# A change to a kernel

A Trainium2 kernel in raw Bass. Each change is traced through the code before it is run; then its result is given, and at the end why.

## The inputs

From the reference program:

~~~python
D_MODEL = 1024
BATCH = 1
SEQ = 1024
DEPTH = 1
DEC_BATCH = 8
DEC_SEQ = 8
PAST_LEN = 2048
PAGE_SIZE = 128
HEAD_DIM = 64
A_WIDTH = D_MODEL // 2
N_HEADS_A = A_WIDTH // HEAD_DIM
IDX_HEADS = 4
IDX_DIM = 64
IDX_SCALE = (IDX_HEADS * IDX_DIM) ** -0.5
ATT_SCALE = HEAD_DIM ** -0.5
TOPK_MAX = 256
Q_BLOCK = 128
REL_BUCKETS = 32
REL_MAX_DIST = 128
HEAD_B = 64
B_WIDTH = D_MODEL // 2
N_HEADS_B = B_WIDTH // HEAD_B
D_DECAY = 64
D_AAA = 64
D_GATE = 128
GN_EPS = 64e-5
D_FF = 4 * D_MODEL
RMS_EPS = 1e-6
RWKV_SPLIT = (B_WIDTH, D_DECAY, B_WIDTH, B_WIDTH, D_AAA, D_GATE)
RWKV_COLS = 3 * B_WIDTH + D_DECAY + D_AAA + D_GATE
RWKV_OFF = 3 * A_WIDTH + IDX_HEADS * IDX_DIM + IDX_DIM + IDX_HEADS
SPLIT_SIZES = (A_WIDTH, A_WIDTH, A_WIDTH, IDX_HEADS * IDX_DIM, IDX_DIM, IDX_HEADS, RWKV_COLS, D_MODEL, D_MODEL)
N_COLS = RWKV_OFF + RWKV_COLS + 2 * D_MODEL
kernel_name = 'hybrid_dsa_rwkv7_gated_step'
~~~

The reference program's inputs, by name, type and shape:

~~~text
x_prompt: float32 [1, 1024, 1024]
x_sample: float32 [8, 8, 1024]
cache_k: float32 [160, 128, 8, 64]
cache_v: float32 [160, 128, 8, 64]
cache_idx_k: float32 [160, 128, 64]
state_wkv: float32 [8, 8, 64, 64]
state_shift: float32 [8, 1024]
page_table: int32 [8, 16]
rel_bias: float32 [32, 8]
norm_mix: float32 [1024]
w_in: float32 [1024, 5700]
rwkv_mu: float32 [1792]
rwkv_w0: float32 [512]
rwkv_w2: float32 [64, 512]
rwkv_a0: float32 [512]
rwkv_a2: float32 [64, 512]
rwkv_g2: float32 [128, 512]
rwkv_k_k: float32 [512]
rwkv_k_a: float32 [512]
rwkv_r_k: float32 [8, 64]
rwkv_ln_w: float32 [512]
rwkv_ln_b: float32 [512]
w_branch_a: float32 [512, 1024]
w_branch_b: float32 [512, 1024]
w_out: float32 [1024, 1024]
norm_mlp: float32 [1024]
w_mlp_in: float32 [1024, 4096]
w_mlp_out: float32 [4096, 1024]
norm_final: float32 [1024]
~~~

## The kernel

This version passes the check below. Parts that the changes do not touch are left out, as marked.

~~~python
import itertools
from contextlib import ExitStack
import concourse.bass as bass
import numpy as np
from concourse import mybir
F32 = mybir.dt.float32
BF16 = mybir.dt.bfloat16
I32 = mybir.dt.int32
ALU = mybir.AluOpType
ACT = mybir.ActivationFunctionType
AX = mybir.AxisListType
ds = bass.ds
D = 1024
KO = D // 128
TP = 1024
NB, ST = 8, 8
TS = NB * ST
NT = TP + TS
NTX = NT + NB
PAST, PAGE = 2048, 128
NPG = PAST // PAGE
# ... lines 22 to 31 left out
B_QI, B_KI, B_R, B_RK, B_RV, B_LO, B_GD, B_Q, B_K, B_V, NBLK = 0, 2, 3, 7, 11, 15, 16, 17, 21, 25, 29
CH = [(0, 384), (384, 384), (768, 320)]
CHX = [(0, 384), (384, 384), (768, 328)]
class Prog:
    def __init__(self, nc, stack):
        self.nc, self.stack = nc, stack
# ... lines 38 to 44 left out
    def sb(self, name, shape, dt=F32, stack=None):
        return (stack or self.stack).enter_context(self.nc.sbuf_tensor(self._name(name), shape, dt))
    def ps(self, name, shape, stack):
        return stack.enter_context(self.nc.psum_tensor(self._name(name), shape, F32))
    def sem(self, name):
        self.sems.append(self.counts.enter_context(self.nc.semaphore(self._name(name))))
        return self.sems[-1]
# ... lines 52 to 70 left out
class Chain:
    def __init__(self, eng, sem):
        self.eng, self.sem, self.n, self.seen = eng, sem, 0, 0
    def mark(self, ins):
        self.n += 1
        ins.then_inc(self.sem, 1)
    def wait(self):
        if self.seen < self.n:
            self.eng.wait_ge(self.sem, self.n)
# ... lines 80 to 83 left out
    def restart(self):
        assert self.seen == self.n, "wait before the loop, and at the end of its body"
        self.eng.sem_clear(self.sem)
# ... lines 87 to 115 left out
NI = TP // 128
SEARCHED = [i for i in range(NI) if (i + 1) * 128 > TOPK]
S_OFF = {i: sum((j + 1) * 128 for j in SEARCHED if j < i) for i in SEARCHED}
S_ALL = sum((i + 1) * 128 for i in SEARCHED)
M_OFF = [sum((j + 1) * 128 for j in range(i)) for i in range(NI + 1)]
NKS = PAST + TS
def load_and_norm(nc, p, x_prompt, x_sample, state_shift, gain, w_in):
    own = ExitStack()
    RING = 4
# ... lines 125 to 137 stand in the diff
    with own, nc.Block() as block:
        @block.sync
        def _(sp):
            for n in range(NI):
                if n >= RING:
                    sp.wait_ge(scaled, n - RING + 1)
                    sp.wait_ge(x_turned, n - RING + 1)
                sp.dma_start(xr[:, n % RING, :], xp[n * 128:n * 128 + 128, :]).then_inc(x_in[n % RING], 16)
# ... lines 146 to 152 left out
            for n, (parts, _, _) in enumerate(projection_blocks(w_in)[0:W_SLOTS]):
                for c0, src in parts:
                    dst = p.w_pr[:, n, :].rearrange("p (k c) -> p k c", k=KO)[:, :, c0:c0 + src.shape[1]]
                    sp.dma_start(dst, src.rearrange("(k p) c -> p k c", p=128)).then_inc(p.w_ready[n], 16)
# ... lines 157 to 166 left out
        def _(pe):
            def turn_h(n):
# ... lines 169 to 171 left out
                for k in range(KO):
                    ins = nc.tensor.transpose(hp[:, n % 2, k * 128:k * 128 + W[n]], hr[0:W[n], n % 2, k * 128:k * 128 + 128],
                                              p.ident[0:W[n], 0:W[n]])
                ins.then_inc(h_turned, 1)
            def turn_x(n):
                r = W[n] if n < NI else TS + NB
                pe.wait_ge(x_in[n % RING], 16 * (n // RING + 1) + (16 if n == NI else 0))
                if n >= 2:
                    pe.wait_ge(x_kept, 2 * n - 2)
# ... lines 181 to 187 left out
                turn_h(n)
        @block.scalar
        def _(act):
            def square(n):
                act.wait_ge(x_in[n % RING], 16 * (n // RING + 1) + (16 if n == NI else 0))
                if n:
                    act.wait_ge(squared, n)
                nc.scalar.activation(sq[0:W[n], :], xr[0:W[n], n % RING, :], ACT.Square,
# ... lines 196 to 211 stand in the diff
                act.wait_ge(squared, n + 1)
                nc.scalar.activation(rt[0:W[n], n:n + 1], ss[0:W[n], n:n + 1], ACT.Sqrt, bias=eps[0:W[n], 0:1],
                                     scale=1.0 / D).then_inc(rooted, 1)
                if n:
# ... lines 216 to 223 stand in the diff
            ch = Chain(dve, chain)
            def scale(n):
                dve.wait_ge(rooted, n + 1)
                ch.done(V.reciprocal(rv[0:W[n], n:n + 1], rt[0:W[n], n:n + 1]))
                if n >= 2:
                    dve.wait_ge(h_turned, n - 1)
                V.tensor_scalar(hr[0:W[n], n % 2, :], xr[0:W[n], n % RING, :], rv[0:W[n], n:n + 1], None, ALU.mult)\
                    .then_inc(scaled, 1)
            def keep_h(n):
                dve.wait_ge(h_turned, n + 1)
                for half in range(2):
                    src = hp[:, n % 2, half * 512:half * 512 + 512].rearrange("p (k t) -> p k t", k=4)[:, :, 0:W[n]]
                    gains = g[:, 4 * half:4 * half + 4].rearrange("p (k o) -> p k o", o=1).to_broadcast([128, 4, W[n]])
                    V.tensor_tensor(p.hT[:, 4 * half:4 * half + 4, n * 128:n * 128 + W[n]], src, gains, ALU.mult)\
# ... lines 238 to 246 left out
def first_of_attention(p):
    rows = [p.shared[:, 4096 + n * NT:4096 + n * NT + NT] for n in range(3)]
    return *rows, p.shared[:, 4096 + 3 * NT:]
# ... lines 250 to 264 left out
def project_score_select(nc, p, w_in, rel_bias, one_hot, idxk_prompt, idxk_sample, cache_idx_k, page_table, shift_prompt,
                         shift_sample, a):
    own = ExitStack()
    def sb(name, shape, dt=F32):
        return p.sb(name, shape, dt, stack=own)
# ... lines 270 to 273 left out
    pages = p.shared.rearrange("p (b c) -> p b c", b=NB)
# ... lines 275 to 278 left out
    flat = p.shared
# ... lines 280 to 290 left out
    with ExitStack() as scoring:
        qi, kw, ki, kt, qw, qws, wd, sct = (p.sb(n, shape, stack=scoring) for n, shape in (
            ("qi", [128, 2, NTX]), ("kw", [68, NTX]), ("ki", [128, NT]),
            ("idx_keys_T", [128, 2, TP]), ("qi_and_weights", [128, 2 * IH, TS]),
# ... lines 295 to 306 left out
    S = {n: p.sem("ps_" + n) for n in names}
    stored = [p.sem(f"ps_stored{s}") for s in range(2)]
    u_in, u_out = ([p.sem(f"ps_u_{n}{s}") for s in range(2)] for n in ("in", "out"))
    page_in = [p.sem(f"ps_page_in{b}") for b in range(NB)]
# ... lines 311 to 318 left out
    BY_ACT = [g for g in range(NPG) if g % 3 == 2]
    BY_SP = [g for g in range(NPG) if g % 3 != 2]
# ... lines 321 to 346 left out
            .then_inc(page_in[b], 16)
    with own, nc.Block() as block:
        @block.sync
        def _(sp):
            def weights():
                for n, (parts, _, _) in list(enumerate(blocks))[SLOTS:]:
                    yield 3 * CHUNK * (n - SLOTS + 1) + 0.2
                    sp.wait_ge(S["made"], 3 * (n - SLOTS + 1))
                    for c0, src in parts:
# ... lines 356 to 369 stand in the diff
                mu = a["rwkv_mu"]
                with nc.allow_non_contiguous_dma(reason="one number per channel"):
                    sp.dma_start(mul[0:64, 0:1], mu[512:576].rearrange("(p o) -> p o", o=1)).then_inc(S["vec_in"], 16)
                    sp.dma_start(mul[64:128, 0:1], mu[1600:1664].rearrange("(p o) -> p o", o=1)).then_inc(S["vec_in"], 16)
                    sp.dma_start(mul[:, 1:2], mu[1664:1792].rearrange("(p o) -> p o", o=1)).then_inc(S["vec_in"], 16)
                yield 12.0
                sp.wait_ge(S["last_kept"], 1)
                sp.dma_start(shift_prompt, last[0:1, :]).then_inc(S["last_out"], 16)
# ... lines 378 to 391 left out
                for h in range(IH):
                    for e in range(2):
                        src = p.proj[B_QI + h // 2, 64 * (h % 2):64 * (h % 2) + 64, TP:NT]
                        sp.dma_start(qw[64 * e:64 * e + 64, h, :], src).then_inc(S["qw_in"], 16)
                    src = p.proj[B_KI, 64 + h:65 + h, TP:NT].to_broadcast([128, TS])
                    sp.dma_start(qw[:, IH + h, :], src).then_inc(S["qw_in"], 16)
                yield PASTS + 1.0
                mu = a["rwkv_mu"]
                with nc.allow_non_contiguous_dma(reason="one number per channel"):
                    for n, src in enumerate((a["rwkv_w0"], a["rwkv_a0"], a["rwkv_k_k"], a["rwkv_k_a"],
                                             a["rwkv_r_k"].rearrange("h d -> (h d)"), a["rwkv_ln_w"], a["rwkv_ln_b"],
                                             mu[0:512], mu[576:1088], mu[1088:1600])):
                        sp.dma_start(p.vec[:, :, n], src.rearrange("(c p) -> p c", p=128)).then_inc(S["vec_in"], 16)
# ... lines 405 to 459 left out
        def _(pool):
# ... lines 461 to 465 left out
            for n, x in enumerate((low, gd)):
                pool.wait_ge(S["kept"], 3 * (4 + n))
                xs, ds_ = (t[:, TP:NT].rearrange("p (b t) -> p b t", b=NB) for t in (x, dif))
                ch.mark(G.tensor_tensor(dif[:, 1:TP], x[:, 0:TP - 1], x[:, 1:TP], ALU.subtract))
# ... lines 470 to 479 left out
        def _(pe):
# ... lines 481 to 507 left out
            def turn_last():
                yield 10.0
                for k in range(KO):
                    ins = nc.tensor.transpose(B[0:1 + NB, 2 + k // 4, (k % 4) * 128:(k % 4) * 128 + 128],
                                              p.hT[:, k, TP - 1:NT:ST], p.ident[:, :])
# ... lines 513 to 525 left out
            def dots_new():
                for u, (i, h, c, n) in enumerate(units):
# ... lines 528 to 536 left out
                    k0 = c if i < NI else TP
# ... lines 538 to 613 left out
        def _(act):
            def keep():
                for n, (_, width, blk) in enumerate(blocks):
                    m_ = n - 5
                    for c, (t0, m) in enumerate(CHX):
# ... lines 619 to 631 left out
                        nc.scalar.copy(dst[:, t0:t0 + m], B[0:width, 6 + q % 2, 0:m]).then_inc(S["kept"], 1)
                    if n in (3, 4):
                        continue
                    act.wait_ge(S["kept"], 3 * n + 3)
                    sem = S["kw_stored"] if n == 0 else S["q_stored"] if n < 3 else stored[m_ % 2]
                    act.dma_start(p.proj[blk, 0:width, :], dst).then_inc(sem, 16)
            def keep_last():
                yield 10.5
# ... lines 640 to 649 stand in the diff
                    yield NEW + ITEM * u + 0.3
                    act.wait_ge(S["dotted"], u + 1)
                    if u == 0:
                        act.wait_ge(S["last_out"], 32)
                    if u >= RING:
                        act.wait_ge(S["added"], u - RING + 1)
                    m = 128 if i < NI else TS
                    nc.scalar.activation(rel[0:m, u % RING, 0:n], B[0:m, u % RING, 0:n], ACT.Relu).then_inc(S["relued"], 1)
            def keep_keys():
                for b in range(NB):
                    for half in range(2):
# ... lines 661 to 664 left out
                        nc.scalar.copy(kt[:, b % 2, half * 512:half * 512 + 512], B[:, half, :]).then_inc(S["kt_made"], 1)
# ... lines 666 to 672 left out
            def keep_pairs():
                for u in range(NPR):
                    for step in BY_ACT2:
                        for c in range(2):
# ... lines 677 to 686 left out
                            nc.scalar.copy(target(u, step, c), product(u, step, c)).then_inc(S["u_act"], 1)
            def count():
                own_tiles = ((128, tiles[-2][2], rank[:, 0:TP], nj - 2), (TS, tiles[-1][2], ties[0:TS, :], nj - 1))
# ... lines 690 to 702 left out
        def _(dve):
# ... lines 704 to 717 left out
            for g in range(3):
# ... lines 719 to 721 left out
                src = B[0:r, g % 2, 0:a * 128].rearrange("p (a c) -> p a c", a=a)[:, :, 0:68]
                V.tensor_copy(kn[0:r, 4 * g:4 * g + a, :], src).then_inc(S["kw_rows"], 1)
# ... lines 724 to 826 left out
            def add_pairs():
                for u in range(NPR):
                    for step in BY_DVE2:
                        for c in range(2):
# ... lines 831 to 833 left out
                            to = target(u, step, c)
                            V.tensor_tensor(to, to, product(u, step, c), ALU.add).then_inc(S["u_dve"], 1)
# ... lines 836 to 866 left out
NC = TP // CK
SERIES, LV = 3, 2
def rwkv_constants():
# ... lines 870 to 877 left out
    half = lambda m: np.concatenate([m[0:64, 0:64], m[0:64, 0:64]], 0)
    eye = np.eye(128, dtype=np.float32)
    parts = {"tri": np.concatenate([half(strict), half(incl)] * 2, 1),
# ... lines 881 to 885 left out
             "lev_s": np.concatenate([m[:, 0:TS] for m in lev[0:3]], 1), "lev0_T": lev[0].T[:, 0:TS].copy()}
    reset = np.ones((128, NT), np.float32)
    reset[:, 0:TP:CK] = 0
    reset[:, TP:NT:ST] = 0
# ... lines 890 to 904 left out
def rwkv(nc, p, a, wkv_prompt, wkv_sample, const_d):
    own = ExitStack()
    w_in = a["w_in"]
    def sb(name, shape, dt=F32):
        return p.sb(name, shape, dt, stack=own)
# ... lines 910 to 931 left out
    aa = p.shared[:, 0:4096].rearrange("p (t a c) -> p t a c", t=2 * NI, a=4)
    xx = sb("X_XT_by_quads", [128, 2, 2, 8, 32])
    x, xt = xx[:, :, 0, :, :], xx[:, :, 1, :, :]
# ... lines 935 to 958 left out
    GB, FB, SB, WXB, EB, TB, YB = 0, 1, 2, 3, 4, 6, 7
# ... lines 960 to 962 left out
    names = ("raw_r", "raw_k", "raw_v", "state_in", "out_p", "out_s", "rw_out", "pe_za", "act_za", "pe_zb", "act_zb", "pe_g",
             "c_ready", "act_exp", "act_sq", "pe_ss", "act_ss", "act_nrm", "k_made", "pe_bon", "bon_done", "tilde",
             "round_made", "gn_mean", "gn_sub", "gn_sq", "gn_var", "gn_kept", "gn_root", "a_made", "a_kept", "n_kept", "h_kept", "p_made", "p_kept",
             "x_made", "x_kept", "shifted", "v_mixed", "xw_kept", "turned", "rows_kept", "av_made", "av_kept", "wx_made", "wx_kept",
# ... lines 967 to 970 left out
    S = {n: p.sem("rw_" + n) for n in names}
    gate_w, h_in = p.w_ready[0:2], p.w_ready[2:4]
    before = [16 * sum(len(parts) for parts, _, _ in projection_blocks(w_in)[0:DIRECT][n::W_SLOTS]) for n in range(W_SLOTS)]
    gate_out = [p.sem(f"rw_gate_out{b}") for b in range(2)]
    WHOLE = {"pe_za": (1, 2, 3), "pe_zb": (4, 5, 3), "pe_ss": (7, 1, 2), "gn_mean": (FB, YB, EB), "gn_var": (FB, YB, EB),
             "pe_g": (SB, WXB, 5), "pe_bon": ()}
    HS = [slice(64 * h, 64 * h + 64) for h in range(2)]
# ... lines 978 to 1020 left out
    with own, nc.Block() as block:
        @block.sync
        def _(sp):
# ... lines 1024 to 1026 left out
            def load_states(i):
                if i:
                    sp.wait_ge(S["out_s"], i * 32)
                for h in range(2):
                    src = a["state_wkv"][:, 2 * i + h, :, :].rearrange("b v k -> v b k")
                    sp.dma_start(sn[:, :, h * 64:h * 64 + 64], src).then_inc(S["state_in"], 16)
# ... lines 1033 to 1062 left out
            def next_rows():
# ... lines 1064 to 1070 left out
                kp = p.shared[:, 0:4096].rearrange("p (s g c) -> p s g c", s=2, g=NPG // 4)
# ... lines 1072 to 1097 left out
        def _(pe):
# ... lines 1099 to 1205 left out
            def hop(i, L, s):
                if s == 0:
                    pe.wait_ge(S["n_kept"], i * 4 + L + 1)
                    by_quad(IB[L], 0, of(xt, L), of(x, L))
                    ins = by_quad(IB[L], 256, of(x, L), of(xt, L))
                elif s == 1:
                    pe.wait_ge(S["h_kept"], i * 4 + L + 1)
                    by_quad(IB[L], 0, of(xt, L), of(x, L))
# ... lines 1214 to 1219 left out
            def level_p(i, L, l):
                if l == 0:
                    pe.wait_ge(S["h_kept"], i * 4 + 2 + L + 1)
                else:
                    pe.wait_ge(S["x_kept"], i * 2 * LV + 2 * (l - 1) + L + 1)
                by_quad(IB[L], 0, diagonal(L), of(x, L)).then_inc(S["p_made"], 1)
            def level_x(i, L, l):
                pe.wait_ge(S["p_kept"], i * 2 * LV + 2 * l + L + 1)
                by_quad(IB[L], 0, of(xt, L), of(pm, L), range(0, 4, 1 if l < LV - 1 else 2))
                by_quad(IB[L], 256, of(pm, L), of(xt, L)).then_inc(S["x_made"], 1)
            def last_p(i, L):
                pe.wait_ge(S["x_kept"], i * 2 * LV + 2 * (LV - 1) + L + 1)
# ... lines 1232 to 1236 left out
            def last_x(i, L):
                pe.wait_ge(S["xw_kept"], i * 16 + 2 * L + 2)
                for n in range(8):
                    for e in range(2):
                        ins = MM(B[Q[2 * e], IB[L], n * 32:n * 32 + 32], pm[Q[2 * e + 1], L, n, :],
                                 xt[Q[2 * e + 1], L, n, :], start=True, stop=True)
                ins.then_inc(S["x_made"], 1)
            def turn(i, t):
# ... lines 1245 to 1256 left out
                for n, src in enumerate((kt[:, tok], bt[:, tok], v[:, tok], ar[:, 0, tok])):
                    ins = nc.tensor.transpose(B[:, TB, n * 128:n * 128 + 128], src, p.ident[:, :])
# ... lines 1259 to 1330 left out
            def sample(i, step):
                kt, bt, ar = kts[i % 2], bts[i % 2], ars[i % 2]
                if step == 0:
                    pe.wait_ge(S["rows_kept"], i * 2 * NI + 2 * NI)
                    pe.wait_ge(S["av_kept"], i * 4 + 4)
                    for n, src in enumerate((kt, bt, v)):
                        ins = nc.tensor.transpose(B[0:TS, TB, n * 128:n * 128 + 128], src[:, TP:NT], p.ident[:, :])
# ... lines 1338 to 1341 left out
                    for h in range(2):
                        for n, left in enumerate((bt, kt)):
                            MM(B[0:TS, SA[h], n * 128:n * 128 + 128].rearrange("p (a c) -> p a c", a=2),
                               left[HS[h], TP:NT], ar[HS[h], :, TP:NT], start=True, stop=True)
                        ins = MM(B[0:TS, SA[h], 256:320], ar[HS[h], 0, TP:NT], bt[HS[h], TP:NT], start=True, stop=True)
# ... lines 1347 to 1370 left out
                elif step == 5:
                    pe.wait_ge(S["ss_kept"], i + 1)
                    pe.wait_ge(S["s_xk"], i * 2 + 2)
                    for h in range(2):
                        MM(B[0:TS, SA[h], :], ar[HS[h], 0, TP:NT], sst[HS[h], :, :].rearrange("p b v -> p (b v)"), start=True,
# ... lines 1376 to 1385 left out
                elif step == 7:
# ... lines 1387 to 1395 left out
                    for b in range(NB):
                        for h in range(2):
                            tok = slice(TP + b * ST, TP + b * ST + ST)
# ... lines 1399 to 1480 left out
        def _(act):
# ... lines 1482 to 1507 left out
            def shifted(x_, to, mu):
                xs_, ts_ = (y_[:, TP:NT].rearrange("p (b t) -> p b t", b=NB) for y_ in (x_, to))
                nc.scalar.mul(to[:, 1:TP], x_[:, 0:TP - 1], mu).then_inc(S["shifted"], 1)
# ... lines 1511 to 1526 left out
            def keys():
                for i in range(HP):
# ... lines 1529 to 1540 left out
                    for c_, (t0, w) in enumerate(CH):
                        yield prelude_at(i, 25.0 + 0.7 * c_, 7.0 + 0.7 * c_)
                        act.wait_ge(S["pe_ss"], i * 3 + c_ + 1)
                        nc.scalar.copy(kn[:, t0:t0 + w], B[:, beside("pe_ss", i)[c_], 0:w]).then_inc(S["act_ss"], 1)
# ... lines 1545 to 1565 left out
            def normalise():
                for i in range(HP):
# ... lines 1568 to 1571 left out
                    for c_, (t0, w) in enumerate(CH):
                        yield norm_at(i, 14.0 + 0.7 * c_)
                        act.wait_ge(S["gn_var"], i * 3 + c_ + 1)
                        nc.scalar.copy(nrm[:, t0:t0 + w], B[:, beside("gn_var", i)[c_], 0:w]).then_inc(S["gn_kept"], 1)
# ... lines 1576 to 1579 left out
            def keep_rows(i, t):
# ... lines 1581 to 1583 left out
                nc.scalar.copy(rows[:, t % 4, :, :].rearrange("p a c -> p (a c)"), B[:, TB, 0:384])\
# ... lines 1585 to 1587 left out
                nc.scalar.copy(wa[:, (t // 2) % 2, 2 * (t % 2):2 * (t % 2) + 2, 64:128],
                               B[:, TB, 384:512].rearrange("p (h c) -> p h c", h=2)).then_inc(S["rows_kept"], 1)
            def keep_values(i, g):
                act.wait_ge(S["av_made"], i * 4 + g + 1)
                src = B[:, TB, 0:256].rearrange("p (j c) -> p j c", j=4)
                nc.scalar.copy(wa[:, g % 2, :, 0:64], src).then_inc(S["av_kept"], 1)
            def keep_hop(i, L, s):
                act.wait_ge(S["p_made"], i * MADE + 2 + 2 * s + L + 1)
                nc.scalar.copy(xx[:, L, :, :, :].rearrange("p a n c -> p (a n c)"), B[:, IB[L], :]).then_inc(S["h_kept"], 1)
            def keep_last_p(i, L):
                act.wait_ge(S["p_made"], i * MADE + MADE - 2 + L + 1)
                for e in range(2):
                    nc.scalar.copy(pm[Q[2 * e + 1], L, :, :],
# ... lines 1601 to 1611 left out
            def keep_inverted(i, g):
# ... lines 1613 to 1615 left out
                nc.scalar.copy(wx[:, g % 2, :, :].rearrange("p j c -> p (j c)"), B[:, WXB, :]).then_inc(S["wx_kept"], 1)
            def keep_y(i, g):
# ... lines 1618 to 1621 left out
                src = B[:, EB:EB + 2, 384:512].rearrange("p e (t c) -> p e t c", t=2)
                nc.scalar.copy(dst, src).then_inc(S["y0_kept"], 1)
            def rounds():
                for i in range(HP):
# ... lines 1626 to 1662 left out
                    nc.scalar.copy(kbv[:, :, :].rearrange("p a c -> p (a c)"), B[0:TS, TB, 0:384]).then_inc(S["s_rows"], 1)
                    yield sample_at(i, 2) + 0.5
                    act.wait_ge(S["ss_turned"], i + 1)
                    nc.scalar.copy(sst[:, :, :].rearrange("p b v -> p (b v)"), B[:, TB, :]).then_inc(S["ss_kept"], 1)
# ... lines 1667 to 1670 left out
                    nc.scalar.copy(so[:, :], B[0:64, SB, 128:256]).then_inc(S["so_kept"], 1)
                    yield sample_at(i, 6) + 0.5
                    act.wait_ge(S["s_um"], i + 1)
                    nc.scalar.copy(us[:, :, :].rearrange("p h v -> p (h v)"), B[0:TS, 4, 256:384]).then_inc(S["s_uk"], 1)
                    yield sample_at(i, 7) + 1.0
                    act.wait_ge(S["s_ym"], i + 1)
                    nc.scalar.copy(y[:, TP:NT], B[:, 5, 0:TS]).then_inc(S["s_yk"], 1)
# ... lines 1678 to 1687 left out
        def _(dve):
# ... lines 1689 to 1695 left out
            def invert_in_place(t, i, at_, sem):
                for n in range(4):
                    yield at_ + 2.0 * n
                    if n == 0:
                        dve.wait_ge(sem, i + 1)
                    cols = t[:, 272 * n:272 * n + 272]
                    ch.mark(V.reciprocal(cols, cols))
            def prelude():
                for i in range(HP):
# ... lines 1705 to 1724 left out
                    ch.mark(V.tensor_copy(fa[:, NC - 1:NC], c[:, TP - 1:TP]))
                    ch.mark(V.tensor_copy(fa[:, NC:NC + NB], c[:, TP + ST - 1:NT:ST]))
# ... lines 1727 to 1781 left out
            def keep_unfolded(i, L):
# ... lines 1783 to 1790 left out
                V.tensor_tensor(ent[:, L, :, :], xt[:, L, :, :], each_chunk(const("eye32")), ALU.add).then_inc(S["n_kept"], 1)
# ... lines 1792 to 1799 left out
            def keep_x(i, L, l):
                dve.wait_ge(S["x_made"], i * (2 * LV + 2) + 2 * l + L + 1)
                if l < LV - 1:
                    to = xx[:, L, :, :, :].rearrange("p a n c -> p (a n c)")
                    V.tensor_tensor(to, to, B[:, IB[L], :], ALU.add).then_inc(S["x_kept"], 1)
                else:
# ... lines 1806 to 1809 left out
                    V.tensor_tensor(xt[:, L, :, :], xt[:, L, :, :], quads(IB[L], 256), ALU.add).then_inc(S["x_kept"], 1)
            def keep_ends(i, g):
                f, ar = fs[i % 2], ars[i % 2]
                dve.wait_ge(S["e_made"], i * 4 + g + 1)
                cs, to = slice(4 * g, 4 * g + 4), slice(4 * (g % 2), 4 * (g % 2) + 4)
# ... lines 1815 to 1819 left out
                V.tensor_tensor(nf[:, to, :].rearrange("p (t e) c -> p e t c", t=2), bank(2), fac, ALU.mult)\
                    .then_inc(S["nf_kept"], 1)
                V.tensor_tensor(mi[:, to, :].rearrange("p (t e) c -> p e t c", t=2), bank(0), eye, ALU.add)\
# ... lines 1823 to 1840 left out
            def sample(i, step):
# ... lines 1842 to 1892 left out
                elif step == 7:
# ... lines 1894 to 1900 left out
                    V.tensor_tensor(y[:, TP:NT], y[:, TP:NT], B[:, 4, 0:TS], ALU.add).then_inc(S["s_ya"], 1)
# ... lines 1902 to 1982 left out
def attention(nc, p, k_prompt, v_prompt, k_sample, v_sample, cache_k, cache_v, page_table):
    own = ExitStack()
    def sb(name, shape, dt=F32):
        return p.sb(name, shape, dt, stack=own)
# ... lines 1987 to 1989 left out
    lg = sb("logits", [128, 4, TP])
# ... lines 1991 to 1996 left out
    NQ, QP = 4, NPG // 4
    W = QP * PAGE
    ids = p.page_ids
    kp = [p.shared[:, n * 2048:n * 2048 + 2048].rearrange("p (g c) -> p g c", g=QP) for n in range(2)]
    kp += [sb("k_pages", [128, QP, HA * DH])]
    vp = sb("v_pages", [128, NPG, HA * DH])
    ktb = sb("k_group_T", [128, 2, HP, W])
# ... lines 2004 to 2014 left out
    R = p.ps("turned_or_scored_ps", [128, 4, 512], own)
    M = p.ps("sample_att_ps", [128, 512], own)
    OS, BK = M[:, 0:128], M[:, 128:256]
# ... lines 2018 to 2028 left out
    S = {n: p.sem("at_" + n) for n in names}
    k_in = [p.sem(f"at_k_in{j}") for j in range(3)]
    v_in = [p.sem(f"at_v_in{j}") for j in range(NQ)]
    HS = [slice(64 * h, 64 * h + 64) for h in range(2)]
# ... lines 2033 to 2041 left out
    with own, nc.Block() as block:
        @block.sync
        def _(sp):
# ... lines 2045 to 2085 left out
            def new_rows():
                for key, dst, blk, name in ((-0.42, qa, B_Q, "new_q"), (0.2, va, B_V, "new_v"), (0.3, ka, B_K, "new_k")):
                    yield key
                    sp.dma_start(dst[:, :, :], p.proj[blk:blk + HP, :, TP:NT].rearrange("c p t -> p c t"))\
# ... lines 2090 to 2127 left out
        def _(pe):
# ... lines 2129 to 2151 left out
            def turn_probs(G, h, g):
                i, t = divmod(G, NI)
                pe.wait_ge(S["exped"], 2 * G + h + 1)
                to = take_turn(i, ("p", t, h, g))
                for j in range(4 * g, min(4 * g + 4, t + 1)):
                    ins = nc.tensor.transpose(to[:, (j % 4) * 128:(j % 4) * 128 + 128],
# ... lines 2158 to 2174 left out
            def prompt():
                for i in range(HP):
                    for m, (name, rows) in enumerate((("v", v), ("k", k))):
                        for g in range(3):
# ... lines 2179 to 2181 left out
                            to = take_turn(i, (name, g))
                            for j in range(4 * g, min(4 * g + 4, NI + 1)):
                                w = 128 if j < NI else TS
                                ins = nc.tensor.transpose(to[0:w, (j % 4) * 128:(j % 4) * 128 + 128],
# ... lines 2186 to 2207 left out
            def turn_keys(b, j, c):
                J = b * NQ + j
# ... lines 2210 to 2213 left out
                to = take(("keys", J, c), S["kt_act" if c % 2 else "kt_dve"], 2 * J + c // 2 + 1)
                for g in range(QP):
                    ins = nc.tensor.transpose(to[:, g * 128:g * 128 + 128], kp[J % 3][:, g, c * 128:c * 128 + 128],
                                              p.ident[:, :])
                ins.then_inc(S["k_turned"], 1)
            def scores(b, j):
                J = b * NQ + j
# ... lines 2221 to 2224 left out
                to = take(("scores", b, j), S["masked"], J + 1)
                for c in range(HP):
                    ins = MM(to[32 * c:32 * c + 32, :], qb[:, b, c, :], ktb[:, J % 2, c, :], start=True, stop=True)
                ins.then_inc(S["scored"], 1)
            def scores_new(b):
                if b == 0:
                    pe.wait_ge(S["new_k"], 16)
                to = take(("new", b), S["masked_new"], b + 1)
                for c in range(HP):
                    ins = MM(to[32 * c:32 * c + 32, 0:TS], qb[:, b, c, :], ka[:, c, :], start=True, stop=True)
                ins.then_inc(S["scored_new"], 1)
            def turn_sample_probs(b, q_):
                pe.wait_ge(S["s_exped"], b + 1)
                to = take(("probs", b, q_), *((S["p_act"], 2 * b + q_ // 2 + 1) if q_ % 2 else
                                              (S["p_dve"], 3 * b + q_ // 2 + 1)))
                if q_ < NQ:
                    for g in range(QP):
                        ins = nc.tensor.transpose(to[:, g * 128:g * 128 + 128],
                                                  ls[:, b % 2, (q_ * QP + g) * 128:(q_ * QP + g) * 128 + 128], p.ident[:, :])
                else:
                    ins = nc.tensor.transpose(to[0:TS, 0:128], ls[:, b % 2, PAST:NKS], p.ident[:, :])
# ... lines 2246 to 2267 left out
            def new_values():
                yield 0.62
                pe.wait_ge(S["new_v"], 16)
                to = take("values", S["vn_made"], 1)
                for c in range(HP):
                    ins = nc.tensor.transpose(to[0:TS, c * 128:c * 128 + 128], va[:, c, :], p.ident[:, :])
# ... lines 2274 to 2300 left out
        def _(act):
            act.dma_start(p.near[:, :, :], bass.AP(p.bias_d.tensor, 127, [[NW - 1, 128], [head, HA], [1, 256]]))\
                .then_inc(S["near_in"], 16)
            def keep_turned(i, key):
                n = i * NTURN + number[key]
                act.wait_ge(S["turned"], n + 1)
                if key[0] in "vk":
# ... lines 2308 to 2313 left out
                    dst, src = rows[0:w, 4 * key[1]:4 * key[1] + a, :], R[0:w, bank[i, key], 0:a * 128]
                    src = src.rearrange("p (a c) -> p a c", a=a)
                else:
# ... lines 2317 to 2322 left out
                    dst, src = pt[:, m % 8, 0:w], R[:, bank[i, key], 0:w]
                nc.scalar.copy(dst, src).then_inc(S["turn_kept"], 1)
# ... lines 2325 to 2331 left out
            def prompt():
                for i in range(HP):
                    for m, name in enumerate("vk"):
                        for g in range(3):
                            yield 2.11 * i + 0.03 * (3 * m + g) + 0.001
                            keep_turned(i, (name, g))
                            if m == 0 and g == 2:
                                if i:
                                    act.wait_ge(S["in_q"], i * 16)
                                nc.scalar.mul(q[:, 0:TP], q[:, 0:TP], SCALE).then_inc(S["scaled"], 1)
# ... lines 2342 to 2354 left out
            def keep_keys():
                for J in range(NB * NQ):
                    b, j = divmod(J, NQ)
                    for c in (1, 3):
# ... lines 2359 to 2362 left out
                        nc.scalar.copy(ktb[:, J % 2, c, :], R[:, bank["keys", J, c], :]).then_inc(S["kt_act"], 1)
            def probs():
# ... lines 2365 to 2367 left out
                nc.scalar.copy(vn[0:TS, :], R[0:TS, bank["values"], :]).then_inc(S["vn_made"], 1)
                for b in range(NB):
# ... lines 2370 to 2373 left out
                    for q_ in (1, 3):
# ... lines 2375 to 2378 left out
                        nc.scalar.copy(pr[:, q_ * QP:q_ * QP + QP, :].rearrange("p g c -> p (g c)"),
# ... lines 2380 to 2388 left out
        def _(dve):
# ... lines 2390 to 2472 left out
            def mask(b, j):
                J = b * NQ + j
# ... lines 2475 to 2481 left out
                if j == NQ - 1:
                    if b == 0:
                        dve.wait_ge(S["bias_in"], 16 * HA)
                    tail = X[:, W - 128:W]
                    ch.done(V.tensor_tensor(tail, tail, p.near_k[:, 0:128], ALU.add))
                V.tensor_tensor_reduce(out=ls[:, s, j * W:j * W + W], in0=X, in1=mk[:, j * W:j * W + W],
# ... lines 2488 to 2509 left out
            def attend():
                for b in range(NB):
# ... lines 2512 to 2532 left out
                    for h in range(2):
                        src = BK[HS[h], :].rearrange("p (c r) -> p c r", c=HP)[:, :, h * ST:h * ST + ST]
                        V.tensor_copy(p.att_t[HS[h], :, TP + b * ST:TP + b * ST + ST], src).then_inc(S["done"], 1)
# ... lines 2536 to 2538 left out
class Halves:
# ... lines 2540 to 2543 left out
    BY_ACT = ("P1", "P5", "P6", "P4")
    BEFORE = {"P2": "P1", "P3": "P6", "P7": "P5"}
    def __init__(self, nc, p, own, tag, kinds, kts):
# ... lines 2547 to 2550 left out
        self.w_in = [p.sem(f"w_in_{tag}{s}") for s in range(self.SLOTS)]
        self.made, self.by_act, self.by_dve = (p.sem(f"{n}_{tag}") for n in ("made", "kept_act", "kept_dve"))
        self.summed = p.sem("summed_" + tag)
        self.chain = p.sem("chain_" + tag)
    def nth_made(self, u, step, c):
        return 14 * u + 2 * self.STEPS.index(step) + c + 1
    def nth_kept(self, u, step, c):
# ... lines 2558 to 2560 left out
        on_act = keep and step in self.BY_ACT
        order = self.BY_ACT if on_act else [s for s in self.STEPS if not keep or s not in self.BY_ACT]
        n = 2 * order.index(step) + c + 1
        return (self.by_act, act + n) if on_act else (self.by_dve, dve + n)
    def load(self, eng, u, src, m1, m2):
# ... lines 2566 to 2568 left out
        k = src.shape[0] // 128
        for n, m in enumerate((m1, m2)):
            eng.dma_start(self.w[:, s, 0:k, 128 * n:128 * n + 128],
                          src[:, m:m + 128].rearrange("(k p) c -> p k c", p=128)).then_inc(self.w_in[s], 16)
# ... lines 2573 to 2584 left out
    def multiply(self, pe, u, right, before=None):
# ... lines 2586 to 2616 left out
    def keep_by_act(self, act, u, rows, steps=BY_ACT):
        for step in steps:
            for c in range(2):
                self.nc.scalar.copy(self.target(step, rows, c), self.out(act, u, step, c)).then_inc(self.by_act, 1)
    def add_by_dve(self, dve, u, step, rows):
        for c in range(2):
# ... lines 2623 to 2625 left out
            to = self.target(step, rows, c)
            self.nc.vector.tensor_tensor(to, to, ps, ALU.add).then_inc(self.by_dve, 1)
# ... lines 2628 to 2631 left out
def merge_and_mlp(nc, p, x1, w_a, w_b, w_out, gain, w_1, w_2):
    own = ExitStack()
# ... lines 2634 to 2654 left out
    rw_in, x_in, g_in, eps_set, a_sums, b_sums, a_gated, m_ready, hm_made, x_sums, squared, sq_added, summed, rooted, \
        rstd, h_ready = (p.sem("mm_" + n) for n in (
            "rw_in", "x_in", "g_in", "eps_set", "a_sums", "b_sums", "a_gated", "m_ready", "hm_made", "x_sums", "squared",
            "sq_added", "summed", "rooted", "rstd", "h_ready"))
    gate_in = [p.sem(f"mm_gate_in{n}") for n in range(2)]
    with own, nc.Block() as block:
        @block.sync
        def _(sp):
            for u in range(2 * H2):
                j = u % H2
                d.load(sp, u, w_a if u < H2 else w_b, j * 128, (j + H2) * 128)
                if u >= 2:
                    if u - 2 < H2:
                        sp.wait_ge(a_gated, u - 1)
                    else:
                        sp.wait_ge(m_ready, 2 * (u - 2 - H2) + 2)
                for n in range(2):
                    sp.dma_start(gate[:, 2 * (u % 2) + n, :], p.gate_d[KO * (u // H2) + j + H2 * n])\
                        .then_inc(gate_in[u % 2], 16)
# ... lines 2674 to 2680 stand in the diff
                        sp.dma_start(g[:, :], gain.rearrange("(k p) -> p k", p=128)).then_inc(g_in, 16)
            for j in range(H2):
                d.load(sp, OUT + j, w_out, j * 128, (j + H2) * 128)
                if j == 2:
                    sp.wait_ge(d.made, 14 * OUT)
                    sp.dma_start(x1[:, KO - 3:KO, :], p.xt_d[KO - 3:KO].rearrange("k p t -> p k t")).then_inc(x_in, 16)
            for r in range(R):
                for j in range(H2):
# ... lines 2689 to 2697 left out
        def _(pe):
            def wants(sem, n, step_, k_):
                def before(step, k):
                    if step == step_ and k == k_:
                        pe.wait_ge(sem, n)
# ... lines 2703 to 2773 left out
        def _(dve):
            V = nc.vector
            ch = Chain(dve, d.chain)
            def half_sums(b, sums, kt, sem):
                b11, b12, b21, b22 = b[:, 0:kt, LO], b[:, 0:kt, HI], b[:, kt:2 * kt, LO], b[:, kt:2 * kt, HI]
                t1, t2, t4 = (sums[:, n, :, :] for n in range(3))
                V.tensor_tensor(t1, b12, b11, ALU.subtract).then_inc(sem, 1)
                dve.wait_ge(sem, 1)
                V.tensor_tensor(t2, b22, t1, ALU.subtract).then_inc(sem, 1)
                V.tensor_tensor(b12, b22, b12, ALU.subtract).then_inc(sem, 1)
                dve.wait_ge(sem, 2)
                V.tensor_tensor(t4, b21, t2, ALU.subtract).then_inc(sem, 1)
# ... lines 2786 to 2881 left out
def norm_rows_out(nc, p, x, gain, y_prompt, y_sample):
    own = ExitStack()
# ... lines 2884 to 2889 left out
    gain_in, eps_set, turned, squared, rooted, chain, kept = (
        p.sem("yo_" + n) for n in ("gain_in", "eps_set", "turned", "squared", "rooted", "chain", "kept"))
    out = [p.sem(f"yo_out{n}") for n in range(4)]
# ... lines 2893 to 2895 left out
    W = [128] * NI + [TS]
    with own, nc.Block() as block:
# ... lines 2898 to 2902 left out
        def _(pe):
            for n in range(N):
                if n >= 4:
                    pe.wait_ge(kept, n - 3)
                for k in range(KO):
                    ins = nc.tensor.transpose(ps[0:W[n], n % 4, k * 128:k * 128 + 128],
                                              x[:, k, n * 128:n * 128 + W[n]], p.ident[:, :])
                ins.then_inc(turned, 1)
        @block.scalar
        def _(act):
            def square(n):
                act.wait_ge(turned, n + 1)
                nc.scalar.activation(sq[0:W[n], n % 2, :], ps[0:W[n], n % 4, :], ACT.Square,
                                     accum_out=ss[0:W[n], n:n + 1]).then_inc(squared, 1)
            square(0)
            act.wait_ge(eps_set, 1)
            for n in range(N):
# ... lines 2920 to 2922 left out
                nc.scalar.activation(rt[0:W[n], n:n + 1], ss[0:W[n], n:n + 1], ACT.Sqrt, bias=eps[0:W[n], 0:1],
                                     scale=1.0 / D).then_inc(rooted, 1)
        @block.vector
        def _(dve):
            ch = Chain(dve, chain)
            dve.wait_ge(gain_in, 16)
            for n in range(N):
                dve.wait_ge(rooted, n + 1)
                ch.done(nc.vector.reciprocal(rv[0:W[n], n:n + 1], rt[0:W[n], n:n + 1]))
                if n >= 4:
                    dve.wait_ge(out[n % 4], 16 * (n // 4))
                nc.vector.scalar_tensor_tensor(out=rows[0:W[n], n % 4, :], in0=ps[0:W[n], n % 4, :],
                                               scalar=rv[0:W[n], n:n + 1], in1=gain_rows[0:W[n], :], op0=ALU.mult,
                                               op1=ALU.mult).then_inc(kept, 1)
        @block.sync
        def _(sp):
            sp.dma_start(gain_rows[:, :], bass.AP(gain.tensor, 0, [[0, 128], [1, D]])).then_inc(gain_in, 16)
            for n in range(N):
                sp.wait_ge(kept, n + 1)
                dst = yp[n * 128:n * 128 + 128, :] if n < NI else ys
                sp.dma_start(dst, rows[0:W[n], n % 4, :]).then_inc(out[n % 4], 16)
            for s in range(4):
                sp.wait_ge(out[s], 16 * len(range(s, N, 4)))
def hybrid_step(nc, a, o, const_d, one_hot):
    stack = ExitStack()
    p = Prog(nc, stack)
    p.proj = p.dram("proj_T", (NBLK, 128, NTX))
    p.xt_d = p.dram("x_T", (KO, 128, NT))
# ... lines 2951 to 2955 left out
    with stack:
# ... lines 2957 to 2962 left out
        p.shared = p.sb("pages_then_AA_and_tildes_then_k_pages", [128, NB * NPG * 64], stack=seen)
        with ExitStack() as first:
            p.w_ready = [p.stack.enter_context(nc.semaphore(f"w_first{n}")) for n in range(W_SLOTS)]
            p.x_stored = [p.stack.enter_context(nc.semaphore(f"x_stored{n}")) for n in range(2)]
# ... lines 2967 to 2988 left out
        p.clear_rest(*p.w_ready, *p.x_stored)
# ... lines 2990 to 2993 left out
_OUTS = {"y_prompt": (1, TP, D), "y_sample": (NB, ST, D), "k_prompt": (1, TP, HA, DH), "v_prompt": (1, TP, HA, DH),
         "idxk_prompt": (1, TP, 64), "wkv_prompt": (1, 8, 64, 64), "shift_prompt": (1, D),
# ... lines 2996 to 3016 left out
~~~

## The check

Each version is built for the chip and then run in the instruction-level simulator with its race detector on. The run must end, and the outputs must be finite and agree with the reference within bounds. A version can fail by a data race, a semaphore race, a deadlock, NaN or inf, wrong values, a read of memory that it has not written, or a refusal by the build. The simulator fills memory that was never written with NaN and refuses most reads of bytes that still belong to an earlier tile.

## Change 1, to the kernel above

~~~diff
--- before.py
+++ after.py
@@ -125,13 +125,15 @@
     xr = p.sb("x_rows", [128, RING, D], stack=own)
     hr = p.sb("h_rows", [128, 2, D], stack=own)
     sq = p.sb("squares", [128, D], stack=own)
-    xt = p.sb("xT", [128, 2, KO, 128], stack=own)
+    xt = p.shared.rearrange("p (n k t) -> p n k t", n=NI, k=KO)
+    xt_s = p.sb("xT_of_samples", [128, KO, TS], stack=own)
     ss, rt, rv = (p.sb(n, [128, NI + 1], stack=own) for n in ("sum_of_squares", "root", "root_inverse"))
     g, eps = p.sb("gain", [128, KO], stack=own), p.sb("eps", [128, 1], stack=own)
     hp, xp_ = p.ps("hT_ps", [128, 2, D], own), p.ps("xT_ps", [128, 2, D], own)
     const_made, neg_made, g_in, eps_set, squared, rooted, chain, scaled, h_turned, h_kept, x_turned, x_kept = (p.sem("ln_" + n) for n in (
         "const_made", "neg_made", "g_in", "eps_set", "squared", "rooted", "chain", "scaled", "h_turned", "h_kept", "x_turned", "x_kept"))
     x_in = [p.sem(f"ln_x_in{n}") for n in range(RING)]
+    last_stored = p.sem("ln_last_stored")
     xt_d = p.xt_d.rearrange("k p t -> p k t")
     xp, xs = x_prompt.rearrange("b t d -> (b t) d"), x_sample.rearrange("b t d -> (b t) d")
     N, W = NI + 1, [128] * NI + [TS]
@@ -196,16 +198,13 @@
                                      accum_out=ss[0:W[n], n:n + 1]).then_inc(squared, 1)
             def keep_x(n):
                 act.wait_ge(x_turned, n + 1)
-                if n >= 2:
-                    act.wait_ge(p.x_stored[n % 2], 16 * (n // 2))
+                to = xt[:, n, :, :] if n < NI else xt_s
                 for half in range(2):
                     src = xp_[:, n % 2, half * 512:half * 512 + 512].rearrange("p (k t) -> p k t", k=4)
-                    nc.scalar.copy(xt[:, n % 2, 4 * half:4 * half + 4, 0:W[n]], src[:, :, 0:W[n]]).then_inc(x_kept, 1)
+                    nc.scalar.copy(to[:, 4 * half:4 * half + 4, :], src[:, :, 0:W[n]]).then_inc(x_kept, 1)
                 if n == NI:
                     src = xp_[:, n % 2, :].rearrange("p (k t) -> p k t", k=KO)[:, :, TS:TS + NB]
                     nc.scalar.copy(p.hT[:, :, NT:NTX], src).then_inc(x_kept, 1)
-                act.wait_ge(x_kept, 2 * n + 2)
-                act.dma_start(xt_d[:, :, n * 128:n * 128 + W[n]], xt[:, n % 2, :, 0:W[n]]).then_inc(p.x_stored[n % 2], 16)
             act.wait_ge(eps_set, 1)
             for n in range(N):
                 square(n)
@@ -216,8 +215,8 @@
                     keep_x(n - 1)
             keep_x(NI)
             act.wait_ge(x_kept, 2 * N + 1)
-            act.wait_ge(p.x_stored[0], 16 * (NI // 2 + 1))
-            act.wait_ge(p.x_stored[1], 16 * (NI // 2))
+            act.dma_start(xt_d[:, :, TP:NT], xt_s[:, :, :]).then_inc(last_stored, 16)
+            act.wait_ge(last_stored, 16)
         @block.vector
         def _(dve):
             V = nc.vector
@@ -356,14 +355,21 @@
                         dst = w[:, n % SLOTS, :].rearrange("p (k c) -> p k c", k=KO)[:, :, c0:c0 + src.shape[1]]
                         sp.dma_start(dst, src.rearrange("(k p) c -> p k c", p=128)).then_inc(w_ready[n % SLOTS], 16)
             def key_pages():
-                yield 0.0
+                yield 2.0
                 sp.wait_ge(S["pt_in"], 16)
                 for n, (b, g) in enumerate((b, g) for b in range(NB) for g in BY_SP):
-                    yield 0.7 * n
+                    yield 2.0 + 0.7 * n
+                    if g == BY_SP[0]:
+                        sp.wait_ge(p.x_stored[b % 2], 16 * (b // 2 + 1))
                     load_page(sp, b, g)
             def once():
                 yield -2.0
                 sp.dma_start(pt[:, :], page_table.rearrange("b (o g) -> o (b g)", o=1)).then_inc(S["pt_in"], 16)
+                yield -1.0
+                xt = p.shared.rearrange("p (n k t) -> p n k t", n=NI, k=KO)
+                for n in range(NI):
+                    sp.dma_start(p.xt_d[:, :, n * 128:n * 128 + 128].rearrange("k p t -> p k t"), xt[:, n, :, :])\
+                        .then_inc(p.x_stored[n % 2], 16)
                 yield -0.5
                 sp.dma_start(oh[:, :], one_hot).then_inc(S["nb_in"], 16)
                 sp.dma_start(rb[:, :], rel_bias).then_inc(S["nb_in"], 16)
@@ -640,10 +646,12 @@
                 act.wait_ge(S["last_turned"], 1)
                 nc.scalar.copy(last[:, :], B[0:1 + NB, 2:4, :].rearrange("p a c -> p (a c)")).then_inc(S["last_kept"], 1)
             def key_pages():
-                yield 0.0
+                yield 5.0
                 act.wait_ge(S["pt_in"], 16)
                 for n, (b, g) in enumerate((b, g) for b in range(NB) for g in BY_ACT):
-                    yield 1.2 * n
+                    yield 5.0 + 1.2 * n
+                    if g == BY_ACT[0]:
+                        act.wait_ge(p.x_stored[b % 2], 16 * (b // 2 + 1))
                     load_page(act, b, g)
             def relu():
                 for u, (i, h, c, n) in enumerate(units):
@@ -2674,7 +2682,7 @@
                 if u == 0:
                     sp.dma_start(rw_t, p.rw_d.rearrange("c p t -> p c t")).then_inc(rw_in, 16)
                 if u == 2:
-                    sp.wait_ge(p.x_stored[0], 16 * (NI // 2 + 1))
+                    sp.wait_ge(p.x_stored[0], 16 * (NI // 2))
                     sp.wait_ge(p.x_stored[1], 16 * (NI // 2))
                     sp.dma_start(x1[:, 0:KO - 3, :], p.xt_d[0:KO - 3].rearrange("k p t -> p k t")).then_inc(x_in, 16)
                     with nc.allow_non_contiguous_dma(reason="one gain per channel"):
~~~

### Trace

1. The diff, hunk by hunk.
 - load_and_norm buffers: `xt` becomes a view of `p.shared` (n=8, k=8, t=128). `xt_s` [128, 8, 64] and the semaphore `last_stored` are new.
 - keep_x: the destination is now `xt[:, n]` or `xt_s`. The `x_stored` wait, the `x_kept` wait and the per-tile store are removed.
 - End of the act block: the sample store goes on `last_stored` and is waited for. The two `x_stored` waits are removed.
 - project_score_select on sp: key_pages starts at 2.0 and waits on `p.x_stored[b % 2]` once per b. `once` gains eight stores of x at -1.0.
 - act key_pages: starts at 5.0, with the same wait once per b.
 - merge_and_mlp: the wait on `x_stored[0]` falls from 16*5 to 16*4.

2. Shape and space. `p.shared` has NB * NPG * 64 = 8 * 16 * 64 = 8192 columns, and the view needs 8 * 8 * 128 = 8192, so tile n is columns 1024n to 1024n+1023. In hybrid_step `p.shared` is allocated on `seen` before `with ExitStack() as first`. The old `xt` took 2*8*128*4 = 8192 bytes per partition and `xt_s` takes 8*64*4 = 2048, so space shrinks by 6144 bytes. The space question closes.

3. keep_x by hand. n=0, half 0: `to[:, 0:4, :]` is [128, 4, 128] and the source is `[:, :, 0:128]`; half 1 fills k 4..7. n=4 fills columns 4096..5119. n=8: `to = xt_s`, width 64 on both sides. ScalarE reads PSUM and writes fp32 SBUF, which is legal. Each destination is written once, so the removed slot-reuse wait on `x_stored` protected only the old two-slot buffer.

4. Does removing `act.wait_ge(x_kept, 2 * n + 2)` expose anything? It guarded the DMA that read the copies, and that DMA is gone from here. PE still uses `pe.wait_ge(x_kept, 2 * n - 2)` before reusing PSUM slot n%2: at n=2 it needs 2, the two copies of tile 0; at n=8 it needs 14, the copies of tiles 0..6. Increments total 9*2 + 1 = 19 = 2*N + 1 with N = 9, and act waits for 19 before the sample store. All copies have finished by then, including those into `p.shared`. `act.wait_ge(last_stored, 16)` covers the one DMA on that semaphore. This hunk closes.

5. The reader of `p.shared` is in the next function, after the act block has waited for 19 copies. The stores in `once` read `xt[:, n, :, :]`, [128, 8, 128], into `p.xt_d[:, :, n*128:...]` rearranged to p, k, t; the shapes match. Every byte was written under the same layout, so no unwritten read follows.

6. Who increments `x_stored` now? The loop `for n in range(NI): sp.dma_start(...).then_inc(p.x_stored[n % 2], 16)` has no wait inside it. `x_stored[0]` receives tiles 0, 2, 4, 6 and `x_stored[1]` receives 1, 3, 5, 7, each ending at 64. The merge_and_mlp waits of 16 * (8 // 2) = 64 are full totals, and the sample tile was waited for separately. The MLP read of `xt_d` is ordered.

7. Which bytes do the page loads overwrite? `pages = p.shared.rearrange("p (b c) -> p b c", b=NB)` gives batch b columns 1024b..1024b+1023, exactly tile b. So the load for b must follow the completed read by store b. `load_page` is mostly left out; the printed part increments `page_in[b]`.

8. The guard: sp, at `g == BY_SP[0]` (g=0), runs `sp.wait_ge(p.x_stored[b % 2], 16 * (b // 2 + 1))`. Trips: b=0 waits for x_stored[0] >= 16; b=3 waits for x_stored[1] >= 32; b=7 waits for x_stored[1] >= 64. act does the same at g=2. The totals are reachable, because all eight stores are issued at key -1.0, before sp's first page at 2.0 in its own stream. Does the merged schedule stall? No new wait depends on anything but those already issued stores. Whether the later page keys (last sp key 2.0 + 0.7*87 = 62.9, formerly 60.9) meet a blocking entry on another stream depends on left-out lines, and no cycle is printed.

9. Does >= 16 mean that store 0 is complete? Stores 0 and 2 can both be in flight on `x_stored[0]`, with 4 and 6 behind them. The Trainium skill's page on DMA bandwidth and descriptors says that a DMA's 16 is a count of engines finishing independently, and that when two DMAs in flight share one semaphore, a wait for 16·(k+1) can pass before DMA k has landed, because the later DMA's engines fill the count. Sixteen may then be 15 increments from store 0 and one from store 2. Being issued by one queue does not help: the same page gives no completion order between DMAs of one engine.

10. Does any line separate them? The parity split separates neighbours 0 and 1 only, not 0 and 2. sp issues 0, 1, ..., 7 back to back with no `wait_ge` between, and act's wait sits on another engine and orders nothing on sp. So the waits for b = 0..5 (16, 32 or 48 of 64) can be met by different increments; only b = 6 and b = 7, waiting for 64, are sound.

11. Compare the old counts. The old keep_x waited for `p.x_stored[n % 2]` at 16 * (n // 2) before it issued store n, so one store was outstanding per semaphore. norm_rows_out behaves alike: the reuse of `out[n % 4]` is gated through `kept`. The change deletes that discipline for x_stored. The consequence is an early page load that overwrites columns store 0 is still reading, a data race behind the semaphore race.

12. Weighing. Space, shapes, totals and the sample store hold. The remaining fault is the partial waits on a semaphore shared by up to four stores in flight, present on every schedule as an ambiguity of the wait. The damage to data is only possible, since it needs a late engine. The forecast is a semaphore race report at the first page wait; the doubt is whether the detector treats stores from one queue as finishing in order.

Verdict before the run: it fails with a semaphore race (chance of passing: 33 in 100).

### Result

The version failed with a semaphore race.

~~~text
SemaphoreRace: SP (I-474) waits for semaphore $104 x_stored0 >= 16, which can be met by SP (I-458) (incremented it to 16) and also by SP (I-464) (incremented it to 64): on hardware the wait may pass after either.
~~~

## Trying a fix

Steps 9 and 10 found it: SP's I-474 is the page wait for x_stored0 >= 16, I-458 and I-464 two of its stores in flight together. The repair needs a full count, 64, in both key_pages; act's partial waits have the same slip, and no new semaphores are needed.

~~~diff
--- before.py
+++ after.py
@@ -361,5 +361,5 @@
                     yield 2.0 + 0.7 * n
                     if g == BY_SP[0]:
-                        sp.wait_ge(p.x_stored[b % 2], 16 * (b // 2 + 1))
+                        sp.wait_ge(p.x_stored[b % 2], 16 * (NI // 2))
                     load_page(sp, b, g)
             def once():
@@ -652,5 +652,5 @@
                     yield 5.0 + 1.2 * n
                     if g == BY_ACT[0]:
-                        act.wait_ge(p.x_stored[b % 2], 16 * (b // 2 + 1))
+                        act.wait_ge(p.x_stored[b % 2], 16 * (NI // 2))
                     load_page(act, b, g)
             def relu():
~~~

Each semaphore gets four stores, so 64 needs all of them, in whatever order they finish. Batch 0 then covers even tiles and batch 1 odd tiles, on both engines, before either overwrites a tile. The stores precede every page in sp's stream and wait for no page, so the larger count adds no cycle. The remaining risk is a hidden fault in the shifted page keys or in left-out users of `p.shared`. Chance of passing: 85 in 100.

The patched version passed the check.

The run confirms that waits for 64 remove the report and that the kept page keys do not deadlock; the patched version was not run on a chip. The patch cures the fault but orders more than the fault required: a batch's pages now wait for all four stores of its parity, where they need only the store of their own tile. The try's "needs a full count" is too strong, since one semaphore per store would also make each wait sound. The forecast's "before either overwrites a tile" is too wide: tile 0 may be overwritten with odd stores still in flight. Act's hunk was not tested alone.

## Why change 1 failed

By the Trainium skill's DMA page, a DMA's 16 counts up to 16 engines that finish independently, so a count of 16, 32 or 48 on one semaphore, with all four of its stores in flight, does not prove that any particular store has finished. Before the change, x sat in its own two-slot buffer, which the page loads did not overwrite; each wait in `keep_x` had at most one store outstanding on its semaphore, and act's two closing waits were for full totals.

On a chip. A chip could be harmed: a page load may overwrite columns of `p.shared` that tile 0's store is still reading, which would put wrong x into `p.xt_d`. No chip run shows this (not run).

The trace in hindsight. The forecast was right, and for the real cause: steps 9 and 10 decided it.

Step 3 is false where it says the removed wait "protected only the old two-slot buffer". `act.wait_ge(p.x_stored[n % 2], 16 * (n // 2))` also kept one store in flight per semaphore, as step 11 then states.

The result settles the closing doubt for this case: in judging this wait on their shared semaphore, the detector does not treat the stores from one queue as finishing in order. Step 8's schedule question rested on left-out lines; the patched version keeps the change's page keys and ran to the end. Step 11's early page load is possible rather than certain, as step 12 says, and the full-total waits rule it out.

To carry over. When several DMAs increment one semaphore, check each wait on it: every increment that the wait does not count must be ordered after the wait, or after the increments that it counts. Where neither holds, wait for the total of the increments in flight, or give each DMA in flight its own semaphore.
